# Feed-forward layers: earlier start of the first weight-sum loads, a new place for the activation sums, and hidden-block transposes moved one step ahead

A Trainium2 kernel in raw Bass, reviewed for correctness before it was run.

## The reference

~~~python
import math
import jax, jax.numpy as jnp
from jax import lax
import numpy as np
D_MODEL = 1024
BATCH = 1
SEQ = 256
DEPTH = 2
N_MIXERS = 2
N_CONV = (DEPTH + 1) // 2
N_ATTN = DEPTH // 2
CONV_WIDTH = 31
N_HEADS = 8
HEAD_DIM = D_MODEL // (2 * N_HEADS)
V_DIM = 2 * HEAD_DIM
Q_BLOCK = 128
NUM_BUCKETS = 32
MAX_EXACT = NUM_BUCKETS // 2
MAX_DISTANCE = 128
D_FF = int(math.ceil(8 * D_MODEL / 3 / 256) * 256)
PLE_DIM = 256
EPS = 1e-6
def rms_norm(x, g):
    xf = x.astype(jnp.float32)
    y = xf * lax.rsqrt(jnp.mean(xf * xf, axis=-1, keepdims=True) + EPS)
    return (y * g.astype(jnp.float32)).astype(x.dtype)
def layer_norm(x, g, b):
    xf = x.astype(jnp.float32)
    mu = jnp.mean(xf, axis=-1, keepdims=True)
    xc = xf - mu
    var = jnp.mean(xc * xc, axis=-1, keepdims=True)
    y = xc * lax.rsqrt(var + EPS) * g.astype(jnp.float32) + b.astype(jnp.float32)
    return y.astype(x.dtype)
def conformer_conv(x, w_pw1, b_pw1, dw_w, dw_b, ln_g, ln_b, w_pw2, b_pw2):
    a = x @ w_pw1 + b_pw1
    u = a[..., :D_MODEL] * jax.nn.sigmoid(a[..., D_MODEL:])
    u = lax.conv_general_dilated(
        u, dw_w[:, None, :].astype(u.dtype), window_strides=(1,),
        padding=[(CONV_WIDTH - 1, 0)],
        dimension_numbers=("NWC", "WIO", "NWC"),
        feature_group_count=D_MODEL) + dw_b
    u = jax.nn.silu(layer_norm(u, ln_g, ln_b))
    return u @ w_pw2 + b_pw2
def t5_bucket(dist):
    n = jnp.maximum(dist, 0)
    is_small = n < MAX_EXACT
    nf = jnp.maximum(n, 1).astype(jnp.float32)
    large = MAX_EXACT + (jnp.log(nf / MAX_EXACT) / math.log(MAX_DISTANCE / MAX_EXACT)
                         * (NUM_BUCKETS - MAX_EXACT)).astype(jnp.int32)
    large = jnp.minimum(large, NUM_BUCKETS - 1)
    return jnp.where(is_small, n, large)
def diff_attention(x, w_qkv, q_g, k_g, lq1, lk1, lq2, lk2, sub_g, w_o, rel_bias, lambda_init):
    B, S, _ = x.shape
    qkv = x @ w_qkv
    q, k, v = jnp.split(qkv, 3, axis=-1)
    q = rms_norm(q.reshape(B, S, N_HEADS, 2, HEAD_DIM), q_g) * (HEAD_DIM ** -0.5)
    k = rms_norm(k.reshape(B, S, N_HEADS, 2, HEAD_DIM), k_g)
    v = v.reshape(B, S, N_HEADS, V_DIM)
    q = jnp.transpose(q, (0, 2, 3, 1, 4))
    k = jnp.transpose(k, (0, 2, 3, 1, 4))
    v = jnp.transpose(v, (0, 2, 1, 3))
    lam = (jnp.exp(jnp.sum(lq1.astype(jnp.float32) * lk1.astype(jnp.float32)))
           - jnp.exp(jnp.sum(lq2.astype(jnp.float32) * lk2.astype(jnp.float32)))
           + lambda_init)
    n_blk = S // Q_BLOCK
    qb = jnp.moveaxis(q.reshape(B, N_HEADS, 2, n_blk, Q_BLOCK, HEAD_DIM), 3, 0)
    k_pos = jnp.arange(S, dtype=jnp.int32)
    def block(args):
        q_blk, bi = args
        q_pos = bi * Q_BLOCK + jnp.arange(Q_BLOCK, dtype=jnp.int32)
        dist = q_pos[:, None] - k_pos[None, :]
        bias = jnp.transpose(rel_bias[t5_bucket(dist)], (2, 0, 1)).astype(jnp.float32)
        logits = jnp.einsum('bhcqd,bhckd->bhcqk', q_blk, k).astype(jnp.float32)
        logits = logits + bias[None, :, None]
        logits = jnp.where(dist >= 0, logits, -jnp.inf)
        probs = jax.nn.softmax(logits, axis=-1)
        w = probs[:, :, 0] - lam * probs[:, :, 1]
        return jnp.einsum('bhqk,bhkd->bhqd', w.astype(v.dtype), v)
    outs = lax.map(block, (qb, jnp.arange(n_blk, dtype=jnp.int32)))
    o = jnp.transpose(outs, (1, 0, 3, 2, 4)).reshape(B, S, N_HEADS, V_DIM)
    o = rms_norm(o, sub_g) * (1.0 - lambda_init)
    return o.reshape(B, S, N_HEADS * V_DIM) @ w_o
def swiglu(x, w_gate, w_up, w_down):
    return (jax.nn.silu(x @ w_gate) * (x @ w_up)) @ w_down
def first_inputs(seed: int = 0) -> dict:
    key = jax.random.key(seed)
    ks = iter(jax.random.split(key, 64))
    f32 = jnp.float32
    def nrm(shape, scale):
        return jax.random.normal(next(ks), shape, f32) * scale
    def gain(shape):
        return 1.0 + nrm(shape, 0.05)
    D = D_MODEL
    return {
        "x": nrm((BATCH, SEQ, D), 1.0),
        "p": nrm((DEPTH, BATCH, SEQ, PLE_DIM), 1.0),
        "conv_norm_g": gain((N_CONV, D)),
        "conv_w_pw1": nrm((N_CONV, D, 2 * D), D ** -0.5),
        "conv_b_pw1": nrm((N_CONV, 2 * D), 0.02),
        "conv_dw_w": nrm((N_CONV, CONV_WIDTH, D), CONV_WIDTH ** -0.5),
        "conv_dw_b": nrm((N_CONV, D), 0.02),
        "conv_ln_g": gain((N_CONV, D)),
        "conv_ln_b": nrm((N_CONV, D), 0.02),
        "conv_w_pw2": nrm((N_CONV, D, D), D ** -0.5),
        "conv_b_pw2": nrm((N_CONV, D), 0.02),
        "attn_norm_g": gain((N_ATTN, D)),
        "attn_w_qkv": nrm((N_ATTN, D, 3 * D), D ** -0.5),
        "attn_q_norm_g": gain((N_ATTN, HEAD_DIM)),
        "attn_k_norm_g": gain((N_ATTN, HEAD_DIM)),
        "attn_lambda_q1": nrm((N_ATTN, HEAD_DIM), 0.1),
        "attn_lambda_k1": nrm((N_ATTN, HEAD_DIM), 0.1),
        "attn_lambda_q2": nrm((N_ATTN, HEAD_DIM), 0.1),
        "attn_lambda_k2": nrm((N_ATTN, HEAD_DIM), 0.1),
        "attn_sub_norm_g": gain((N_ATTN, V_DIM)),
        "attn_w_o": nrm((N_ATTN, D, D), D ** -0.5),
        "rel_bias": nrm((NUM_BUCKETS, N_HEADS), 0.5),
        "ffn_norm_g": gain((DEPTH, D)),
        "ffn_w_gate": nrm((DEPTH, D, D_FF), D ** -0.5),
        "ffn_w_up": nrm((DEPTH, D, D_FF), D ** -0.5),
        "ffn_w_down": nrm((DEPTH, D_FF, D), D_FF ** -0.5),
        "ple_norm_g": gain((DEPTH, D)),
        "ple_w_gate": nrm((DEPTH, D, D), D ** -0.5),
        "ple_w_proj": nrm((DEPTH, PLE_DIM, D), PLE_DIM ** -0.5),
    }
def first_block(x, p, conv_norm_g, conv_w_pw1, conv_b_pw1, conv_dw_w, conv_dw_b, conv_ln_g,
              conv_ln_b, conv_w_pw2, conv_b_pw2, attn_norm_g, attn_w_qkv, attn_q_norm_g,
              attn_k_norm_g, attn_lambda_q1, attn_lambda_k1, attn_lambda_q2, attn_lambda_k2,
              attn_sub_norm_g, attn_w_o, rel_bias, ffn_norm_g, ffn_w_gate, ffn_w_up, ffn_w_down,
              ple_norm_g, ple_w_gate, ple_w_proj):
    h = x
    for i in range(DEPTH):
        j = i // N_MIXERS
        if i % N_MIXERS == 0:
            u = rms_norm(h, conv_norm_g[j])
            h = h + conformer_conv(u, conv_w_pw1[j], conv_b_pw1[j], conv_dw_w[j], conv_dw_b[j],
                                   conv_ln_g[j], conv_ln_b[j], conv_w_pw2[j], conv_b_pw2[j])
        else:
            lambda_init = 0.8 - 0.6 * math.exp(-0.3 * i)
            u = rms_norm(h, attn_norm_g[j])
            h = h + diff_attention(u, attn_w_qkv[j], attn_q_norm_g[j], attn_k_norm_g[j],
                                   attn_lambda_q1[j], attn_lambda_k1[j], attn_lambda_q2[j],
                                   attn_lambda_k2[j], attn_sub_norm_g[j], attn_w_o[j],
                                   rel_bias, lambda_init)
        u = rms_norm(h, ffn_norm_g[i])
        h = h + swiglu(u, ffn_w_gate[i], ffn_w_up[i], ffn_w_down[i])
        gate = jax.nn.sigmoid(rms_norm(h, ple_norm_g[i]) @ ple_w_gate[i])
        h = h + gate * (p[i] @ ple_w_proj[i])
    return h
DEPTH_2 = 1
CHUNK = 64
SGU_BLOCK = 128
D_A = 1024
A_GROUPS = 8
A_GROUP_DIM = D_A // A_GROUPS
D_B = 1024
POOL_WINDOWS = (2, 4, 8, 16)
B_GROUPS = len(POOL_WINDOWS)
B_GROUP_DIM = D_B // B_GROUPS
D_C = 1024
CONV_WIDTH_2 = 3
N_BRANCH = 3
SPLIT_SIZES = (D_A, D_A, D_A, D_B, D_B, D_C, D_C, D_C, D_C, N_BRANCH * D_MODEL)
N_IN = sum(SPLIT_SIZES)
SPLIT_OFFSETS = tuple(int(o) for o in np.cumsum(SPLIT_SIZES)[:-1])
RMS_EPS = 1e-6
LN_EPS = 1e-5
def rmsnorm(x, g):
    xf = x.astype(jnp.float32)
    y = xf * lax.rsqrt(jnp.mean(xf * xf, axis=-1, keepdims=True) + RMS_EPS)
    return (y * g.astype(jnp.float32)).astype(x.dtype)
def layernorm(x, g, b):
    xf = x.astype(jnp.float32)
    mu = jnp.mean(xf, axis=-1, keepdims=True)
    var = jnp.mean(jnp.square(xf - mu), axis=-1, keepdims=True)
    y = (xf - mu) * lax.rsqrt(var + LN_EPS)
    return (y * g.astype(jnp.float32) + b.astype(jnp.float32)).astype(x.dtype)
def chunk_causal_mask():
    c = jnp.arange(SGU_BLOCK) // CHUNK
    return c[None, :] <= c[:, None]
def spatial_gating(u, v, w_s, b_s, ln_g, ln_b):
    bsz, s, _ = v.shape
    v = layernorm(v, ln_g, ln_b)
    vb = v.reshape(bsz, s // SGU_BLOCK, SGU_BLOCK, A_GROUPS, A_GROUP_DIM)
    w = jnp.where(chunk_causal_mask()[None], w_s, jnp.zeros_like(w_s))
    mixed = jnp.einsum('gij,bnjgc->bnigc', w, vb) + b_s.T[:, :, None]
    return u * mixed.reshape(bsz, s, D_A)
def multiscale_pool(p, w_g, b_g, scale):
    bsz, s, _ = p.shape
    pf = p.astype(jnp.float32)
    csum = jnp.cumsum(pf, axis=1)
    pos1 = jnp.arange(1, s + 1, dtype=jnp.int32)
    outs = []
    for k, win in enumerate(POOL_WINDOWS):
        sl = slice(k * B_GROUP_DIM, (k + 1) * B_GROUP_DIM)
        cg = csum[..., sl]
        shifted = jnp.pad(cg, ((0, 0), (win, 0), (0, 0)))[:, :s]
        count = jnp.minimum(pos1, win).astype(jnp.float32)[:, None]
        outs.append((cg - shifted) / count - pf[..., sl])
    d = jnp.concatenate(outs, axis=-1).astype(p.dtype)
    d = d.reshape(bsz, s, B_GROUPS, B_GROUP_DIM)
    y = jnp.einsum('bsgc,gcd->bsgd', d, w_g).reshape(bsz, s, D_B) + b_g
    return y * scale
def causal_depthwise_conv(h, w, b):
    s = h.shape[1]
    hp = jnp.pad(h, ((0, 0), (CONV_WIDTH_2 - 1, 0), (0, 0)))
    y = sum(w[k] * hp[:, k:k + s] for k in range(CONV_WIDTH_2))
    return y + b
def second_inputs(seed: int = 0) -> dict:
    key = jax.random.key(seed)
    ks = jax.random.split(key, 20)
    def nrm(k, shape, scale):
        return jax.random.normal(k, shape, jnp.float32) * scale
    L = DEPTH_2
    return {
        "x": nrm(ks[0], (BATCH, SEQ, D_MODEL), 1.0),
        "norm_g": 1.0 + nrm(ks[1], (L, D_MODEL), 0.05),
        "w_in": nrm(ks[2], (L, D_MODEL, N_IN), D_MODEL ** -0.5),
        "sgu_ln_g": 1.0 + nrm(ks[3], (L, D_A), 0.05),
        "sgu_ln_b": nrm(ks[4], (L, D_A), 0.02),
        "sgu_w": nrm(ks[5], (L, A_GROUPS, SGU_BLOCK, SGU_BLOCK), SGU_BLOCK ** -0.5),
        "sgu_b": 1.0 + nrm(ks[6], (L, A_GROUPS, SGU_BLOCK), 0.05),
        "pool_w": nrm(ks[7], (L, B_GROUPS, B_GROUP_DIM, B_GROUP_DIM), B_GROUP_DIM ** -0.5),
        "pool_b": nrm(ks[8], (L, D_B), 0.01),
        "pool_scale": 1.0 + nrm(ks[9], (L, D_B), 0.1),
        "conv_w": nrm(ks[10], (L, CONV_WIDTH_2, D_C), CONV_WIDTH_2 ** -0.5),
        "conv_b": nrm(ks[11], (L, D_C), 0.01),
        "w_branch_a": nrm(ks[12], (L, D_A, D_MODEL), D_A ** -0.5),
        "w_branch_b": nrm(ks[13], (L, D_B, D_MODEL), D_B ** -0.5),
        "w_branch_c": nrm(ks[14], (L, D_C, D_MODEL), D_C ** -0.5),
        "w_out": nrm(ks[15], (L, D_MODEL, D_MODEL), D_MODEL ** -0.5),
        "final_g": 1.0 + nrm(ks[16], (D_MODEL,), 0.05),
    }
def second_block(x, norm_g, w_in, sgu_ln_g, sgu_ln_b, sgu_w, sgu_b, pool_w, pool_b,
              pool_scale, conv_w, conv_b, w_branch_a, w_branch_b, w_branch_c,
              w_out, final_g):
    bsz, s, _ = x.shape
    for l in range(DEPTH_2):
        h = rmsnorm(x, norm_g[l])
        proj = jnp.einsum('bsd,dn->bsn', h, w_in[l])
        a_u, a_v, a_z, b_p, b_z, c_h, c_b, c_c, c_z, gate_logits = jnp.split(
            proj, SPLIT_OFFSETS, axis=-1)
        ya = spatial_gating(jax.nn.gelu(a_u), jax.nn.gelu(a_v), sgu_w[l], sgu_b[l],
                            sgu_ln_g[l], sgu_ln_b[l]) * jax.nn.silu(a_z)
        yb = multiscale_pool(b_p, pool_w[l], pool_b[l], pool_scale[l]) * jax.nn.silu(b_z)
        yc = c_b * causal_depthwise_conv(c_c * c_h, conv_w[l], conv_b[l]) * jax.nn.silu(c_z)
        gates = jax.nn.sigmoid(gate_logits.reshape(bsz, s, N_BRANCH, D_MODEL))
        merged = (gates[:, :, 0] * jnp.einsum('bsc,cd->bsd', ya, w_branch_a[l])
                  + gates[:, :, 1] * jnp.einsum('bsc,cd->bsd', yb, w_branch_b[l])
                  + gates[:, :, 2] * jnp.einsum('bsc,cd->bsd', yc, w_branch_c[l]))
        x = x + jnp.einsum('bsd,de->bse', merged, w_out[l])
    return rmsnorm(x, final_g)
def setup_inputs(seed=0):
    out = dict(first_inputs(seed))
    for name, value in second_inputs(seed + 1).items():
        if name != "x":
            out[name + "_2"] = value
    return out
def reference(
    x, p, conv_norm_g, conv_w_pw1, conv_b_pw1, conv_dw_w, conv_dw_b, conv_ln_g, conv_ln_b,
    conv_w_pw2, conv_b_pw2, attn_norm_g, attn_w_qkv, attn_q_norm_g, attn_k_norm_g,
    attn_lambda_q1, attn_lambda_k1, attn_lambda_q2, attn_lambda_k2, attn_sub_norm_g, attn_w_o,
    rel_bias, ffn_norm_g, ffn_w_gate, ffn_w_up, ffn_w_down, ple_norm_g, ple_w_gate, ple_w_proj,
    norm_g_2, w_in_2, sgu_ln_g_2, sgu_ln_b_2, sgu_w_2, sgu_b_2, pool_w_2, pool_b_2,
    pool_scale_2, conv_w_2, conv_b_2, w_branch_a_2, w_branch_b_2, w_branch_c_2, w_out_2,
    final_g_2,
):
    x = first_block(
        x, p, conv_norm_g, conv_w_pw1, conv_b_pw1, conv_dw_w, conv_dw_b, conv_ln_g, conv_ln_b,
        conv_w_pw2, conv_b_pw2, attn_norm_g, attn_w_qkv, attn_q_norm_g, attn_k_norm_g,
        attn_lambda_q1, attn_lambda_k1, attn_lambda_q2, attn_lambda_k2, attn_sub_norm_g,
        attn_w_o, rel_bias, ffn_norm_g, ffn_w_gate, ffn_w_up, ffn_w_down, ple_norm_g,
        ple_w_gate, ple_w_proj,
    )
    return second_block(
        x, norm_g_2, w_in_2, sgu_ln_g_2, sgu_ln_b_2, sgu_w_2, sgu_b_2, pool_w_2, pool_b_2,
        pool_scale_2, conv_w_2, conv_b_2, w_branch_a_2, w_branch_b_2, w_branch_c_2, w_out_2,
        final_g_2,
    )
_drawn_inputs = setup_inputs
def setup_inputs(seed=0):
    import zlib
    import numpy as np
    out = dict(_drawn_inputs(seed))
    spreads = {}
    factors = {'conv_b_pw1': 3.064,
     'conv_ln_b': 3.394,
     'attn_q_norm_g': 2.681,
     'attn_k_norm_g': 2.743,
     'attn_lambda_k2': 4.135,
     'ple_norm_g': 5.14,
     'sgu_ln_g_2': 8.0,
     'sgu_ln_b_2': 48.807,
     'sgu_b_2': 8.0,
     'pool_b_2': 8.0,
     'pool_scale_2': 3.62,
     'conv_b_2': 50.073,
     'attn_lambda_k1': 2.856}
    for name, (base, spread) in spreads.items():
        noise = np.random.default_rng([zlib.crc32(name.encode()), seed]).standard_normal(out[name].shape)
        drawn = base * np.exp(spread * noise) if base else spread * noise
        out[name] = __import__('jax').numpy.asarray(drawn.astype(out[name].dtype))
    for name, factor in factors.items():
        out[name] = (out[name] * factor).astype(out[name].dtype)
    return out
~~~

## The kernel before

This version passed the check below.

Parts that the change does not touch are left out, as marked.

~~~python
import math
from contextlib import ExitStack
import numpy as np
import concourse.bass as bass
from concourse import mybir
F32 = mybir.dt.float32
F32R = mybir.dt.float32r
I32 = mybir.dt.int32
ALU = mybir.AluOpType
ACT = mybir.ActivationFunctionType
AX = mybir.AxisListType.X
P = 128
SEQ, D = 256, 1024
TT = SEQ // P
KB = D // P
DFF = 2816
PLE = 256
TAPS = 31
HEADS = 8
HD = 64
NBUCKET = 32
EPS = 1e-6
LN_EPS_2 = 1e-5
LAMBDA_INIT = 0.8 - 0.6 * math.exp(-0.3)
NEG = -1e30
WINDOWS = (2, 4, 8, 16)
HALF = 2048
RAW, SPLIT = 4, 3
GU = DFF // 256
DIRECT = (1, 4)
BY_TILE = (2, 5)
PAIRED = (0, 3)
BLOCKS = ((0, 1), (1, 2), (2, 4), (4, 6), (6, 8))
STEPS = (0, 1, (2, 3), 4, (5, 6), 7, (8, 9), 10)
PAIRS = [s for s in STEPS if isinstance(s, tuple)]
NPAIR = len(PAIRS)
WITHIN = {(2, 3): (0, 1), (5, 6): (2, 4), (8, 9): (5, 7)}
BEHIND = {4: (3,), 7: (6,), 10: (9, 8, 10)}
TURNED = {(2, 3): (1, None), (5, 6): (2, 4), (8, 9): (5, 7), 1: (0,), 4: (3,), 7: (6,), 10: (9,)}
LAST_DOWN = BEHIND[10][-1]
FFN_ORDER = []
for _step in STEPS:
    if isinstance(_step, tuple):
        FFN_ORDER += [(_step, "B11"), (_step, "T1"), (_step, "T2"), (_step, "B22"), ("down", WITHIN[_step][0]),
                      (_step, "B21"), (_step, "T4"), ("down", WITHIN[_step][1]), (_step, "T3")]
    else:
        FFN_ORDER += [("gu", _step, 0), ("gu", _step, 1)] + [("down", i) for i in BEHIND.get(_step, ())]
FFN_AT = {key: o for o, key in enumerate(FFN_ORDER)}
STREAM = [("pw1", 8), ("proj0", 1), ("pw2", 4), ("ffn0", len(FFN_ORDER)), ("ple0", 4), ("qkv", 12), ("proj1", 1),
          ("wo", 4), ("ffn1", len(FFN_ORDER)), ("ple1", 4), ("av", 4), ("au", 4), ("az", 4), ("ga", 4), ("wa", 4),
          ("bp", 4), ("bz", 4), ("poolw", 1), ("gb", 4), ("wb", 4), ("cc", 16), ("gc", 4), ("wc", 4),
          ("wout", 4)]
G, NOP = {}, 0
for _name, _n in STREAM:
    G[_name] = NOP
    NOP += _n
def ffn_at(layer, *key):
    return G[f"ffn{layer}"] + FFN_AT[key]
SUM_OF_OP = {ffn_at(layer, p, name): (layer, p, name) for layer in range(2) for p in PAIRS
             for name in ("T1", "T2", "T3", "T4")}
PIECES = [o for o in range(NOP) if o not in SUM_OF_OP]
NPIECE = len(PIECES)
PIECE_OF = {o: p for p, o in enumerate(PIECES)}
B12_ROW = {(layer, p): NPIECE + NPAIR * layer + i for layer in range(2) for i, p in enumerate(PAIRS)}
SUM_SLOT = {"T1": 0, "T2": 1, "T3": 1, "T4": 2}
def pair_no(layer, p):
    return NPAIR * layer + PAIRS.index(p) + 1
MADE = []
for _layer in range(2):
# ... lines 70 to 74 left out
MADE_NO = {key: i + 1 for i, key in enumerate(MADE)}
PCOL, PCOLS = {}, 0
# ... lines 77 to 81 left out
CONV_PE = 4
PW_ORDER = (0, 4, 1, 5, 2, 6, 7, 3)
POOL_LO = (*range(2, 11), G["ple0"] + 1, G["ple1"] + 1)
PW_AT = {f: q for q, f in enumerate(PW_ORDER)}
PADDED = 288
LANE, QUADS, ROUNDS = 32, 4, 8
SPREAD = 4 * (ROUNDS - 1) + SEQ
HELD_PIECE = 13
def build(nc, ws, x_tok, p_feat, par, rows, lam_rows, rel, onehot, sgu_w, pool_m, toep, u_scr, out):
    ctx = ExitStack()
    with ctx:
        def sb(name, shape, dt=F32):
            return ctx.enter_context(nc.sbuf_tensor(name, shape, dt))
        def sem(name):
            return ctx.enter_context(nc.semaphore(name))
# ... lines 97 to 104 left out
        q_hi = sb("q_hi", [P, 4, 4, P], F32R)
        q_lo = sb("q_lo", [P, 4, 4, P], F32R)
        prm = sb("prm", [P, PCOLS])
        ident = sb("ident", [P, P])
# ... lines 109 to 116 left out
        NA = 17664
        arena = sb("arena", [P, NA])
        banks = [ctx.enter_context(nc.psum_tensor(f"bank{b}", [P, 512], F32)) for b in range(8)]
        def view(off, *dims):
            n = int(np.prod(dims))
            assert off + n <= NA
            v = arena[:, off:off + n]
            if len(dims) == 1:
                return v
            names = "abcd"[:len(dims)]
            return v.rearrange(f"p ({' '.join(names)}) -> p {' '.join(names)}",
                               **{c: d for c, d in zip(names, dims)})
        v_f = view(0, KB, SEQ)
        x_s = view(4336, TT, D)
# ... lines 131 to 140 left out
        row_b2 = view(8432, D)
        p_t0 = view(9456, 2, SEQ)
        sig = view(10480, 2, SEQ)
        wide = view(10992, 3, SEQ)
        y_part = wide[:, 0, :]
        y_sums = wide[:, 1, :]
        one_32nd = st[:, 86:87]
        y_diag = wide[:, 2, :].rearrange("p (t c) -> p t c", t=TT)
        pp = view(15616, TT, D)
        stage = view(0, 2, 512)
        stage_x = view(0, 4, 512)
        silu_t = view(1024, 2, 256)
        hids = [view(1536, 2, 256), view(3584, 2, 256), view(11264, 2, 256)]
        c_11, c_22, c_12 = view(2048, 512), view(2560, 512), view(3072, 512)
        sums = view(5120, 3, HALF)
        q_f32 = view(5120, 4, 4, P)
        x_f32 = view(9216, KB, SEQ)
        gate_t = view(2048, 2, 512)
        prod_t = view(3072, 2, 512)
        junk = view(4096, D)
        wt = view(1024, 2, 384)
        sq_o = view(1792, 2, P)
        oo = view(2048, TT, D)
        rec = view(4864, HEADS, 4)
        qk_t = arena[:, 5120:7168].rearrange("p (i t c) -> p i t c", i=2, t=TT)
        sq_t = view(0, TT, 512)
        qk_v = view(7168, 16)
        vv = view(7680, TT, D)
        q_f = view(9728, 4, SEQ)
        k_f = view(10752, 4, SEQ)
        toep_t = view(11776, HEADS, 384)
# ... lines 172 to 204 left out
        def S(name):
            if name not in ev:
                ev[name] = sem(name)
            return ev[name]
        def lo_ready(eng, g):
            if g == 0:
                eng.wait_ge(S("first_lo_b"), 1)
            elif g in POOL_LO:
                eng.wait_ge(S("lo_pool"), POOL_LO.index(g) + 1)
            else:
                eng.wait_ge(lo_done, g - len([p for p in POOL_LO if p < g]))
        def staged(key):
            if key[0] in PAIRED:
                m, n, t = key
                return x_f32[:, 4 * n:4 * n + 4, t * P:(t + 1) * P]
            v = stage_x[:, job_no[key], :] if key[0] == "x" else stage[:, job_no[key] % 2, :]
            return v.rearrange("p (k c) -> p k c", k=4)
        def operand(o):
            if o in SUM_OF_OP:
                return sums[:, SUM_SLOT[SUM_OF_OP[o][2]], :]
            return raw[:, PIECE_OF[o] % RAW, :]
        def loaded(eng, p):
            eng.wait_ge(raw_loaded[p % RAW], 16 * (p // RAW + 1))
        def operand_there(eng, o):
            if o in SUM_OF_OP:
                layer, p, name = SUM_OF_OP[o]
                sum_there(eng, layer, p, name)
            else:
                loaded(eng, PIECE_OF[o])
        def sum_there(eng, layer, p, name):
            n = pair_no(layer, p)
            if name == "T1":
                eng.wait_ge(S("t1_in"), 32 * n)
            elif name == "T4":
                eng.wait_ge(S("t4_in"), 32 * n)
            elif name == "T2":
                eng.wait_ge(S("t2"), n)
            else:
# ... lines 243 to 245 left out
        filled = {}
        jobs = {}
        job_no = {}
        block = ctx.enter_context(nc.Block())
        @block.sync
        def _(sp):
            for t in range(TT):
                sp.dma_start(h[:, t, :], x_tok[t * P:(t + 1) * P, :]).then_inc(S(f"ld_h{t}"), 16)
            sp.dma_start(prm[:, :], par).then_inc(S("ld_par"), 16)
            sp.dma_start(raw[:, 0, 0:D], ws[0][:, 0:D]).then_inc(S("raw_first"), 16)
            sp.dma_start(raw[:, 0, D:HALF], ws[0][:, D:HALF]).then_inc(raw_loaded[0], 16)
            for g in range(1, NPIECE):
                if g == RAW:
# ... lines 259 to 261 left out
                if g >= RAW:
                    old = PIECES[g - RAW]
                    lo_ready(sp, old)
                    for layer in range(2):
                        for p in PAIRS:
                            if old == ffn_at(layer, p, "B22"):
                                sum_there(sp, layer, p, "T2")
                            if old == ffn_at(layer, p, "B21"):
                                sum_there(sp, layer, p, "T3")
                if g == HELD_PIECE:
                    sp.wait_ge(S("ld_u0"), 128)
                sp.dma_start(raw[:, g % RAW, :], ws[g]).then_inc(raw_loaded[g % RAW], 16)
            for n_ in range(2):
                sp.wait_ge(S("out_ready_0"), n_ + 1)
# ... lines 276 to 283 left out
        def _(pe):
# ... lines 285 to 308 left out
            def passes(g, dst, a_hi, a_lo, t, ks, cols, first, last, wait_low):
                s = g % SPLIT
                for j, (a_part, w_part) in enumerate(((a_hi, w_hi), (a_lo, w_hi), (a_hi, w_lo))):
                    if j == 2 and wait_low:
                        lo_ready(pe, g)
                    for i, (k, c) in enumerate(zip(ks, cols)):
                        ins = pe.matmul(dst, tok(a_part, k, t), w_part[:, s, c],
                                        start=first and j == 0 and i == 0, stop=last and j == 2 and i == len(ks) - 1)
                return ins
            def wait_job(*keys):
                for key in keys:
                    pe.wait_ge(*jobs[key])
            def token_chunk(key, g0, a_hi, a_lo, ready=None, between=None, release=None, hooks={}, at=0):
                for a in range(2):
                    pe.wait_ge(hi_done, g0 + a + 1)
                    for t in range(TT):
# ... lines 325 to 333 left out
                        elif t == 1:
                            ins.then_inc(w_used, 1)
                        for step in hooks.get((a, t), ()):
                            step()
                    if a == 0 and between:
                        between()
            def transpose_job(key, src, wait, gain, direct=False):
                pe.wait_ge(*wait)
                n = job_no[key] = len(job_no)
                b = 2 + n % 2
                begin(b)
                for k in range(4):
                    ins = pe.transpose(banks[b][:, k * P:(k + 1) * P], src[:, k * P:(k + 1) * P], ident[:, :])
                if gain:
                    count["gain"] += 1
                    jobs[key] = (S("x_split"), count["gain"])
                end(("tr",) + key, b, ins, release=jobs[key] if direct else None)
                if not gain:
                    jobs[key] = released[b]
            def h_release(m, n):
                return lambda t: (S("h_done"), 4 * m + 2 * n + t + 1)
# ... lines 355 to 371 left out
            def projection(layer, g, bank, between=None):
                pe.wait_ge(S("p_split"), layer + 1)
                lo_ready(pe, g)
                for t in range(TT):
                    for n in range(2):
# ... lines 377 to 379 left out
            def feature_passes(key, g, b, release):
                pe.wait_ge(hi_done, g + 1)
                begin(b)
                for c in range(2):
                    for j, (w_part, x_part) in enumerate(((w_hi, x_hi), (w_hi, x_lo), (w_lo, x_hi))):
                        if c == 0 and j == 2:
                            lo_ready(pe, g)
                        for k in range(KB):
                            w = slice(k * 256 + c * P, k * 256 + (c + 1) * P)
# ... lines 389 to 391 left out
            def feature_piece(key, g, b, release=None, ready=None):
                lo_ready(pe, g)
                begin(b)
                for c in range(2):
# ... lines 396 to 406 left out
            def product(key, o, a_hi, a_lo, b, start, release):
                pe.wait_ge(hi_done, o + 1)
                begin(b)
                for j, (a_part, w_part) in enumerate(((a_hi, w_hi), (a_lo, w_hi), (a_hi, w_lo))):
                    if j == 2:
                        lo_ready(pe, o)
                    for k in range(4):
                        ins = pe.matmul(banks[b][:, :], a_part[:, k, :], w_part[:, o % SPLIT, k * 512:(k + 1) * 512],
# ... lines 415 to 417 left out
            def ffn(layer, m):
                g0 = G[f"ffn{layer}"]
                t_bank = 3
                def hidden_job(i):
                    begin(t_bank)
                    for t in range(TT):
# ... lines 424 to 427 left out
                    end(("tr", "hid", layer, i), t_bank, ins)
                    jobs[("hid", layer, i)] = released[t_bank]
                def down(i):
                    g = ffn_at(layer, "down", i)
                    first, last = i == 0, i == LAST_DOWN
                    wait_job(("hid", layer, i))
# ... lines 434 to 445 left out
                            elif n == 1 and t == 1:
                                ins.then_inc(w_used, 1)
                            if last and (n, t) in ((0, 1), (1, 0)):
                                h_job(m + 1, 0, n)
                t0, t1 = slice(0, P), slice(P, 2 * P)
                def of_x(k, t):
                    return x_hi[:, 4 * k:4 * k + 4, t], x_lo[:, 4 * k:4 * k + 4, t]
                def of_q(j):
                    return q_hi[:, j, :, :], q_lo[:, j, :, :]
                def single(i):
                    token_chunk(("gu", layer, i), ffn_at(layer, "gu", i, 0), x_hi, x_lo,
                                ready=ready_from(m) if i == 0 else None, at=1 if i > 1 else 0,
                                release=lambda t: (S("hidden"), MADE_NO[layer, i, t]),
                                between=(lambda: hidden_job(TURNED[i][0])) if i else None,
                                hooks=later(m, 1) if i == 0 else {})
                    for j, k in enumerate(BEHIND.get(i, ())):
                        if j:
                            hidden_job(k)
                        down(k)
                def pair(p):
                    one, two = p
                    n = pair_no(layer, p)
                    if n == NPAIR * layer + 1:
                        pe.wait_ge(S("q_lo"), layer + 1)
                    b1, b2, b4 = 0, 2, 1
                    turned, within = TURNED[p], WITHIN[p]
                    product(("p1", n), ffn_at(layer, p, "B11"), *of_x(0, t0), b1, True, (S("c_11"), 2 * n - 1))
                    hidden_job(turned[0])
                    product(("p5", n), ffn_at(layer, p, "T1"), *of_q(0), b4, True, (S("c_22"), 2 * n - 1))
                    product(("p6", n), ffn_at(layer, p, "T2"), *of_q(1), b1, False, (S("c_12"), 2 * n - 1))
                    if turned[1] is not None:
                        hidden_job(turned[1])
                    product(("p3", n), ffn_at(layer, p, "B22"), *of_q(2), b4, False, (S("c_12"), 2 * n))
                    down(within[0])
                    product(("p2", n), ffn_at(layer, p, "B21"), *of_x(1, t0), b2, True, (S("c_11"), 2 * n))
                    product(("p7", n), ffn_at(layer, p, "T4"), *of_q(3), b1, False, (S("c_22"), 2 * n))
                    down(within[1])
                    product(("p4", n), ffn_at(layer, p, "T3"), *of_x(1, t1), b1, False, (S("hidden"), MADE_NO[layer, one, 1]))
                for step in STEPS:
                    if isinstance(step, tuple):
                        pair(step)
                    else:
                        single(step)
            def ple(layer, m):
# ... lines 490 to 502 left out
            def x_job(n, t):
# ... lines 504 to 506 left out
                else:
                    pe.wait_ge(S("x_scaled_1"), n + 1)
                job_no[key] = len(job_no)
                for k in range(4):
                    ins = pe.transpose(banks[b][:, k * P:(k + 1) * P], x_s[:, t, n * 512 + k * P:n * 512 + (k + 1) * P],
                                       ident[:, :])
                count["gain"] += 1
                jobs[key] = (S("x_split"), count["gain"])
                end(("tr",) + key, b, ins, release=jobs[key])
            for n in range(2):
                for t in range(TT):
# ... lines 518 to 523 left out
            def first_piece():
                b = (0, 5)
                for n in range(2):
# ... lines 527 to 532 left out
                    pe.wait_ge(S("t_hi"), 2 * n + 2)
                    for j, (w_part, x_part) in enumerate(((w_hi, x_hi), (w_hi, x_lo), (w_lo, x_hi))):
                        if j == 1:
                            wait_job(("x", n, 0), ("x", n, 1))
# ... lines 537 to 583 left out
            pe.wait_ge(S("p_split"), 1)
            lo_ready(pe, G["proj0"])
            for n in range(2):
                projection_part(0, G["proj0"], (1, 4)[n], 0, n)
# ... lines 588 to 597 left out
            begin(2)
            for t, b in enumerate((3, 2)):
                end(("var", t), b, pe.matmul(banks[b][:, 0:1], y_sums[:, t * P:(t + 1) * P], one_32nd, start=True, stop=True),
                    release=(S("y_var"), t + 1))
# ... lines 602 to 604 left out
            for t in range(TT):
                ins = pe.matmul(banks[3][:, t * P:(t + 1) * P], ones[:, :], y_diag[:, t, :], start=True, stop=True)
            end("y_row", 3, ins, release=(S("scaled"), len(BLOCKS)))
            projection_part(0, G["proj0"], 6, 1, 1)
            keep_warm(6, 7)
            def z_ready(k):
                for i, (f0, f1) in enumerate(BLOCKS):
                    if k == f0:
                        pe.wait_ge(S("v_split"), i + 1)
            def by_feature(key, g0, release):
                for a in range(2):
                    lo_ready(pe, g0 + a)
                    s = (g0 + a) % SPLIT
                    for k in range(4):
# ... lines 619 to 650 left out
            def weights(hd):
                def go():
                    pe.wait_ge(S("w_mix"), hd + 1)
                    n = job_no[("w", hd)] = len(job_no)
                    b = 2 + n % 2
                    begin(b)
# ... lines 657 to 760 left out
            g = G["poolw"]
            lo_ready(pe, g)
            for w in range(4):
                pe.wait_ge(*filled[("pool", w)][3])
# ... lines 765 to 801 left out
        def _(pool):
# ... lines 803 to 874 left out
            pool.tensor_tensor(st[:, 84:86], st[:, 82:84], st2[:, 56:58], ALU.pow).then_inc(S("y_r"), 1)
            pool.wait_ge(S("v_split"), len(BLOCKS))
            biased(1)
            pool.wait_ge(S("h_done"), 4)
            pool.wait_ge(S("toep_out"), 16)
            pool.dma_start(toep_t[:, :, 0:SEQ], bass.AP(toep.tensor, P - 1, [[383, P], [P * 384, HEADS], [1, SEQ]])) \
                .then_inc(S("ld_toep"), 16)
            pool.dma_start(toep_t[:, :, SEQ:384], bass.AP(toep.tensor, 2 * P - 1, [[383, P], [P * 384, HEADS], [1, P]])) \
                .then_inc(S("ld_toep"), 16)
            def h_factor(m):
                pool.wait_ge(S("h_ss"), 4 * m + 4)
                c = 4 * (m % 2)
                link(pool.tensor_tensor(st[:, 8:10], st[:, c:c + 2], st[:, c + 2:c + 4], ALU.add))
                link(pool.tensor_scalar(st2[:, 58:60], st[:, 8:10], 1.0 / D, EPS, ALU.mult, ALU.add))
                pool.tensor_tensor(st2[:, 2 * m:2 * m + 2], st2[:, 58:60], st2[:, 56:58], ALU.pow).then_inc(S("r_done"), 1)
            def input_sums(m):
                layer = PAIRED.index(m)
                for n_ in range(2):
                    for t in range(TT):
                        freed(pool, ("tr", m, n_, t))
                a11, a12 = x_f32[:, 0:4, 0:P], x_f32[:, 4:8, 0:P]
                a21, a22 = x_f32[:, 0:4, P:2 * P], x_f32[:, 4:8, P:2 * P]
                link(pool.tensor_tensor(q_f32[:, 0, :, :], a21, a22, ALU.subtract))
                link(pool.tensor_tensor(q_f32[:, 1, :, :], q_f32[:, 0, :, :], a11, ALU.subtract))
                link(pool.tensor_tensor(q_f32[:, 2, :, :], q_f32[:, 1, :, :], a12, ALU.add))
                pool.tensor_tensor(q_f32[:, 3, :, :], a11, a21, ALU.subtract).then_inc(S("q_sums"), 1)
                pool.wait_ge(S("q_hi"), layer + 1)
                pool.wait_ge(S("q_sums"), layer + 1)
                pool.tensor_tensor(flat4(q_lo), flat4(q_f32), flat4(q_hi).bitcast(F32), ALU.subtract).then_inc(S("q_lo"), 1)
            def flat4(z):
                return z.rearrange("p i k c -> p (i k c)")
            def weight_sums(layer):
                for i, p in enumerate(PAIRS):
                    n = pair_no(layer, p)
                    b12 = ws[B12_ROW[layer, p]]
                    if i:
                        lo_ready(pool, ffn_at(layer, PAIRS[i - 1], "T1"))
                        sum_there(pool, layer, PAIRS[i - 1], "T2")
                    else:
                        pool.wait_ge(S("q_lo"), layer + 1)
                    pool.dma_start(sums[:, 0, :], ws[PIECE_OF[ffn_at(layer, p, "B11")]]).then_inc(S("t1_in"), 16)
                    if i:
                        lo_ready(pool, ffn_at(layer, PAIRS[i - 1], "T4"))
                    else:
                        for n_ in range(2):
                            for t in range(TT):
                                pool.wait_ge(*jobs[(PAIRED[layer], n_, t)])
                    pool.dma_start(sums[:, 2, :], b12).then_inc(S("t4_in"), 16)
                    pool.wait_ge(S("t1_in"), 32 * n - 16)
                    pool.dma_start(sums[:, 0, :], b12, accum_op=ALU.add).then_inc(S("t1_in"), 16)
                    pool.wait_ge(S("t4_in"), 32 * n - 16)
                    pool.dma_start(sums[:, 2, :], ws[PIECE_OF[ffn_at(layer, p, "B22")]], accum_op=ALU.add)                         .then_inc(S("t4_in"), 16)
            h_factor(0)
            input_sums(0)
            weight_sums(0)
            low(G["ple0"] + 1)
            h_factor(1)
            h_factor(2)
            for n_ in range(4):
                pool.wait_ge(S("qk_ss"), 2 * n_ + 2)
                c = slice(16 + 16 * (n_ % 2), 32 + 16 * (n_ % 2))
                link(pool.tensor_scalar(qk_v, st[:, c], 1.0 / HD, EPS, ALU.mult, ALU.add))
                pool.tensor_tensor(st2[:, c], qk_v, st2[:, 56:57].to_broadcast([P, 16]), ALU.pow).then_inc(S("qk_r"), 1)
            for n_ in range(2):
                pool.wait_ge(S("o_ss"), 8 * n_ + 8)
                c = slice(16 + 8 * n_, 24 + 8 * n_)
                link(pool.tensor_scalar(st2[:, c], st[:, 48 + 8 * n_:56 + 8 * n_], 1.0 / P, EPS, ALU.mult, ALU.add))
                pool.tensor_tensor(st2[:, c], st2[:, c], st2[:, 56:57].to_broadcast([P, 8]), ALU.pow).then_inc(S("o_r"), 1)
            pool.wait_ge(S("h_done"), 16)
            pool.dma_start(ln_row, bcast(rows, 1, 2)).then_inc(S("ld_sgu"), 16)
            pool.dma_start(sgu_t, sgu_w).then_inc(S("ld_sgu"), 16)
            h_factor(3)
            input_sums(3)
            weight_sums(1)
            low(G["ple1"] + 1)
            h_factor(4)
            h_factor(5)
            pool.wait_ge(S("ld_sgu"), 32)
            pool.wait_ge(S("lo_pool"), len(POOL_LO))
            pool.wait_ge(S("r_done"), 6)
            pool.memset(sgu_t[HD:P, :, 0:HD], 0.0).then_inc(S("sgu_masked"), 1)
            pool.wait_ge(S("h_done"), 24)
            pool.dma_start(pm, pool_m).then_inc(S("ld_pm"), 16)
            pool.wait_ge(S("sgu_ready"), 2)
            pool.dma_start(pool_row, bcast(rows, 3, 2)).then_inc(S("ld_pool"), 16)
            for t in range(TT):
                for q in range(2):
                    freed(pool, ("mixed", t, q))
# ... lines 963 to 971 left out
        def _(act):
# ... lines 973 to 1014 left out
            def ffn(layer, m, gname):
                g0 = G[f"ffn{layer}"]
                def hidden_hi(i):
                    bank, _ = take(act, ("tr", "hid", layer, i))
                    k0 = (2 * i) % KB
# ... lines 1020 to 1028 left out
                def single(i):
                    g = ffn_at(layer, "gu", i, 0)
                    ahead(g)
                    while left:
                        left.pop()()
                    if i:
                        hidden_hi(TURNED[i][0])
                        ahead(g + 1)
                    else:
                        act.wait_ge(S("r_done"), m + 1)
                    for t in range(TT):
                        bank, _ = take(act, (("gu", layer, i), t))
                        gated(i, t, bank[:, 0:256])
                        if i == 0 and t == 0:
                            ahead(g + 1)
                    if i == 0:
                        act.wait_ge(S("q_sums"), layer + 1)
                        act.activation(q_hi.rearrange("p i k c -> p (i k c)"), q_f32.rearrange("p i k c -> p (i k c)"),
                                       ACT.Copy).then_inc(S("q_hi"), 1)
                    for j, k in enumerate(BEHIND.get(i, ())):
                        if j:
                            hidden_hi(k)
                        ahead(ffn_at(layer, "down", k))
                def pair(p):
                    one, two = p
                    n, o = pair_no(layer, p), ffn_at(layer, p, "B11")
                    turned = TURNED[p]
                    ahead(o)
                    bank, _ = take(act, ("p1", n))
                    act.activation(c_11, bank[:, :], ACT.Copy).then_inc(S("c_11"), 1)
                    ahead(o + 1)
                    hidden_hi(turned[0])
                    bank, _ = take(act, ("p5", n))
                    act.activation(c_22, bank[:, :], ACT.Copy).then_inc(S("c_22"), 1)
                    ahead(o + 2)
                    if turned[1] is not None:
                        hidden_hi(turned[1])
                    bank, _ = take(act, ("p6", n))
                    act.activation(c_12, bank[:, :], ACT.Copy).then_inc(S("c_12"), 1)
# ... lines 1068 to 1201 left out
            for t, n_ in ((0, 0), (0, 1)):
                bank, free = take(act, ("proj", 0, t, n_))
                act.activation(pp[:, t, n_ * 512:(n_ + 1) * 512], bank[:, :], ACT.Copy).then_inc(free, 1)
            for i, (f0, f1) in enumerate(BLOCKS):
                act.wait_ge(S("scaled"), i + 1)
                for f in range(f0, f1):
# ... lines 1208 to 1439 left out
        def _(dve):
# ... lines 1441 to 1457 left out
            def rsqrt(src, v, yy, tmp, scale, eps, done, fill={}):
# ... lines 1459 to 1464 left out
                steps += [lambda i: tt(tmp[i], yy[i], yy[i], ALU.mult),
                          lambda i: stt(out=tmp[i], in0=v[i], scalar=-0.5, in1=tmp[i], op0=ALU.mult, op1=ALU.mult),
                          lambda i: stt(out=yy[i], in0=tmp[i], scalar=1.5, in1=yy[i], op0=ALU.add, op1=ALU.mult)] * 3
                at = [0] * len(src)
                for j, step in enumerate(steps):
                    for i in range(len(src)):
                        if j:
                            dve.wait_ge(dve_step, at[i])
                        ins = step(i)
                        if j == len(steps) - 1 and i == len(src) - 1:
                            ins.then_inc(done, 1)
                        else:
# ... lines 1477 to 1479 left out
                    if j in fill:
                        fill[j]()
                if len(src) > 1:
                    dve.wait_ge(dve_step, n[0])
            hi_count = [0]
            stage_read = [0, 0]
            split_count = [0]
            def gain_block(key, gain):
                bank, free = take(dve, ("tr",) + key)
                s = job_no[key] % 2
                if stage_read[s] and key[0] != "x" and key[0] not in PAIRED:
                    dve.wait_ge(S("x_split"), stage_read[s])
                dve.tensor_tensor(staged(key),
# ... lines 1493 to 1526 left out
            def ffn(layer, m, gname):
                g0 = G[f"ffn{layer}"]
                def hidden_lo(i):
                    bank, free = take(dve, ("tr", "hid", layer, i))
                    k0 = (2 * i) % KB
                    hi_count[0] += 1
                    dve.wait_ge(S("t_hi"), hi_count[0])
                    dve.tensor_tensor(z_lo[:, k0:k0 + 2, :], bank[:, :].rearrange("p (k s) -> p k s", k=2),
                                      z_hi[:, k0:k0 + 2, :].bitcast(F32), ALU.subtract).then_inc(free, 1)
                def gated(i, t, up):
                    n = MADE_NO[layer, i, t]
                    dve.wait_ge(S("silu"), n)
                    dve.scalar_tensor_tensor(out=hids[i % 3][:, t, :], in0=up, scalar=st2[:, 2 * m + t:2 * m + t + 1],
                                             in1=silu_t[:, n % 2, :], op0=ALU.mult, op1=ALU.mult).then_inc(S("hidden"), 1)
                left = []
                def second_sum(p):
                    n = pair_no(layer, p)
                    if PAIRS.index(p):
                        lo_ready(dve, ffn_at(layer, PAIRS[PAIRS.index(p) - 1], "T3"))
                    sum_there(dve, layer, p, "T1")
                    g = PIECE_OF[ffn_at(layer, p, "B22")]
                    loaded(dve, g)
                    dve.tensor_tensor(sums[:, 1, :], sums[:, 0, :], raw[:, g % RAW, :], ALU.add).then_inc(S("t2"), 1)
                def third_sum(p):
                    n = pair_no(layer, p)
                    lo_ready(dve, ffn_at(layer, p, "T2"))
                    g = PIECE_OF[ffn_at(layer, p, "B21")]
                    loaded(dve, g)
                    dve.tensor_tensor(sums[:, 1, :], sums[:, 1, :], raw[:, g % RAW, :], ALU.add).then_inc(S("t3"), 1)
                def single(i):
                    g = ffn_at(layer, "gu", i, 0)
                    ahead(g)
                    while left:
                        left.pop()()
                    if i:
                        hidden_lo(TURNED[i][0])
                        ahead(g + 1)
                    for t in range(TT):
                        bank, _ = take(dve, (("gu", layer, i), t))
                        gated(i, t, bank[:, 256:512])
                        if i == 0 and t == 0:
                            ahead(g + 1)
                    after = STEPS[STEPS.index(i) + 1] if i < GU - 1 else None
                    if isinstance(after, tuple):
                        second_sum(after)
                    for j, k in enumerate(BEHIND.get(i, ())):
                        if j:
                            hidden_lo(k)
                        ahead(ffn_at(layer, "down", k))
                def pair(p):
                    one, two = p
                    n, o = pair_no(layer, p), ffn_at(layer, p, "B11")
                    turned = TURNED[p]
                    ahead(o)
                    hidden_lo(turned[0])
                    ahead(o + 1)
                    ahead(o + 2)
                    if turned[1] is not None:
                        hidden_lo(turned[1])
                    p_53, _ = take(dve, ("p3", n))
                    dve.wait_ge(S("c_12"), 2 * n - 1)
                    dve.tensor_tensor(c_12, p_53[:, :], c_12, ALU.subtract).then_inc(S("c_12"), 1)
                    ahead(o + 3)
# ... lines 1590 to 1679 left out
            def taps_on_vector(f, side):
                last = [0, 0]
                dve.wait_ge(S("u"), PW_AT[f] + 1)
                if f:
                    dve.wait_ge(S("conv"), f)
                sums = (banks[6][:, 0:SEQ], banks[6][:, SEQ:2 * SEQ])
                for tap in range(TAPS):
                    if tap in side:
                        side[tap]()
                    c, shifted, w = tap % 2, u_pad[:, slot[f], tap:tap + SEQ], col("dw_w", f * TAPS + tap)
                    if tap == 0:
                        ins = dve.tensor_scalar(sums[0], shifted, w, col("dw_b", f), ALU.mult, ALU.add)
                    elif tap == 1:
                        ins = dve.tensor_scalar(sums[1], shifted, w, None, ALU.mult)
                    else:
                        dve.wait_ge(dve_step, last[c])
                        ins = dve.scalar_tensor_tensor(out=y_odd[:, f % 2, :] if tap == TAPS - 2 else sums[c], in0=shifted, scalar=w, in1=sums[c],
                                                       op0=ALU.mult, op1=ALU.add)
                    n[0] += 1
                    ins.then_inc(dve_step, 1)
                    last[c] = n[0]
                dve.wait_ge(dve_step, n[0])
                dve.tensor_tensor(y[:, f, :], sums[0], y_odd[:, f % 2, :], ALU.add).then_inc(S("conv"), 1)
            gated(0)
            taps_on_vector(0, {13: lambda: gated(4), 28: lambda: gated(1)})
# ... lines 1705 to 1741 left out
            scaled(4)
            for i in range(2, len(BLOCKS)):
                v_split(i)
            ahead(G["pw2"] + 1)
# ... lines 1746 to 2048 left out
def kernel(**inputs):
# ... lines 2050 to 2114 left out
    features("q_g", np.tile(a["attn_q_norm_g"][0], 2))
    features("k_g", np.tile(a["attn_k_norm_g"][0], 2))
# ... lines 2117 to 2138 left out
    args = [nc.dram_tensor(k, v.shape, F32, kind="ExternalInput").ap() for k, v in arrays.items()]
    toep = nc.dram_tensor("toep", (HEADS, P, 384), F32).ap()
    u_scr = nc.dram_tensor("u_scr", (4, P, PADDED), F32).ap()
    out = nc.dram_tensor("out_0", (SEQ, D), F32, kind="ExternalOutput").ap()
# ... lines 2143 to 2146 left out
~~~

## The change

The change shortens the waits around the first paired step of each feed-forward layer. It moves `q_f32` out of `sums` slot 0 into slot 1, so that the load of B11 can start as soon as the norm factor is known, and the accumulation of B12 into T1 without waiting for the activation sums to be split. The tensor engine's wait on `q_lo` moves behind the first product, which does not use the sums, and the vector engine takes a `q_lo` wait before it first overwrites slot 1. At the end of the layer, each remaining hidden block is transposed one down-projection earlier, so that its split overlaps matmuls.

~~~diff
--- before.py
+++ after.py
@@ -152,9 +152,9 @@
         silu_t = view(1024, 2, 256)
         hids = [view(1536, 2, 256), view(3584, 2, 256), view(11264, 2, 256)]
         c_11, c_22, c_12 = view(2048, 512), view(2560, 512), view(3072, 512)
         sums = view(5120, 3, HALF)
-        q_f32 = view(5120, 4, 4, P)
+        q_f32 = view(7168, 4, 4, P)
         x_f32 = view(9216, KB, SEQ)
         gate_t = view(2048, 2, 512)
         prod_t = view(3072, 2, 512)
         junk = view(4096, D)
@@ -457,21 +457,22 @@
                                 ready=ready_from(m) if i == 0 else None, at=1 if i > 1 else 0,
                                 release=lambda t: (S("hidden"), MADE_NO[layer, i, t]),
                                 between=(lambda: hidden_job(TURNED[i][0])) if i else None,
                                 hooks=later(m, 1) if i == 0 else {})
-                    for j, k in enumerate(BEHIND.get(i, ())):
-                        if j:
-                            hidden_job(k)
+                    behind = BEHIND.get(i, ())
+                    for j, k in enumerate(behind):
+                        if j + 1 < len(behind):
+                            hidden_job(behind[j + 1])
                         down(k)
                 def pair(p):
                     one, two = p
                     n = pair_no(layer, p)
-                    if n == NPAIR * layer + 1:
-                        pe.wait_ge(S("q_lo"), layer + 1)
                     b1, b2, b4 = 0, 2, 1
                     turned, within = TURNED[p], WITHIN[p]
                     product(("p1", n), ffn_at(layer, p, "B11"), *of_x(0, t0), b1, True, (S("c_11"), 2 * n - 1))
                     hidden_job(turned[0])
+                    if n == NPAIR * layer + 1:
+                        pe.wait_ge(S("q_lo"), layer + 1)
                     product(("p5", n), ffn_at(layer, p, "T1"), *of_q(0), b4, True, (S("c_22"), 2 * n - 1))
                     product(("p6", n), ffn_at(layer, p, "T2"), *of_q(1), b1, False, (S("c_12"), 2 * n - 1))
                     if turned[1] is not None:
                         hidden_job(turned[1])
@@ -886,10 +887,22 @@
                 c = 4 * (m % 2)
                 link(pool.tensor_tensor(st[:, 8:10], st[:, c:c + 2], st[:, c + 2:c + 4], ALU.add))
                 link(pool.tensor_scalar(st2[:, 58:60], st[:, 8:10], 1.0 / D, EPS, ALU.mult, ALU.add))
                 pool.tensor_tensor(st2[:, 2 * m:2 * m + 2], st2[:, 58:60], st2[:, 56:58], ALU.pow).then_inc(S("r_done"), 1)
-            def input_sums(m):
-                layer = PAIRED.index(m)
+            def flat4(z):
+                return z.rearrange("p i k c -> p (i k c)")
+            def second_part(name, layer, p):
+                n = pair_no(layer, p)
+                if name == "T1":
+                    pool.wait_ge(S("t1_in"), 32 * n - 16)
+                    pool.dma_start(sums[:, 0, :], ws[B12_ROW[layer, p]], accum_op=ALU.add).then_inc(S("t1_in"), 16)
+                else:
+                    pool.wait_ge(S("t4_in"), 32 * n - 16)
+                    pool.dma_start(sums[:, 2, :], ws[PIECE_OF[ffn_at(layer, p, "B22")]], accum_op=ALU.add) \
+                        .then_inc(S("t4_in"), 16)
+            def first_sums(m):
+                layer, p = PAIRED.index(m), PAIRS[0]
+                pool.dma_start(sums[:, 0, :], ws[PIECE_OF[ffn_at(layer, p, "B11")]]).then_inc(S("t1_in"), 16)
                 for n_ in range(2):
                     for t in range(TT):
                         freed(pool, ("tr", m, n_, t))
                 a11, a12 = x_f32[:, 0:4, 0:P], x_f32[:, 4:8, 0:P]
@@ -897,36 +910,28 @@
                 link(pool.tensor_tensor(q_f32[:, 0, :, :], a21, a22, ALU.subtract))
                 link(pool.tensor_tensor(q_f32[:, 1, :, :], q_f32[:, 0, :, :], a11, ALU.subtract))
                 link(pool.tensor_tensor(q_f32[:, 2, :, :], q_f32[:, 1, :, :], a12, ALU.add))
                 pool.tensor_tensor(q_f32[:, 3, :, :], a11, a21, ALU.subtract).then_inc(S("q_sums"), 1)
+                second_part("T1", layer, p)
                 pool.wait_ge(S("q_hi"), layer + 1)
                 pool.wait_ge(S("q_sums"), layer + 1)
                 pool.tensor_tensor(flat4(q_lo), flat4(q_f32), flat4(q_hi).bitcast(F32), ALU.subtract).then_inc(S("q_lo"), 1)
-            def flat4(z):
-                return z.rearrange("p i k c -> p (i k c)")
+                for n_ in range(2):
+                    for t in range(TT):
+                        pool.wait_ge(*jobs[(m, n_, t)])
+                pool.dma_start(sums[:, 2, :], ws[B12_ROW[layer, p]]).then_inc(S("t4_in"), 16)
+                second_part("T4", layer, p)
             def weight_sums(layer):
-                for i, p in enumerate(PAIRS):
-                    n = pair_no(layer, p)
-                    b12 = ws[B12_ROW[layer, p]]
-                    if i:
-                        lo_ready(pool, ffn_at(layer, PAIRS[i - 1], "T1"))
-                        sum_there(pool, layer, PAIRS[i - 1], "T2")
-                    else:
-                        pool.wait_ge(S("q_lo"), layer + 1)
+                for before, p in zip(PAIRS, PAIRS[1:]):
+                    lo_ready(pool, ffn_at(layer, before, "T1"))
+                    sum_there(pool, layer, before, "T2")
                     pool.dma_start(sums[:, 0, :], ws[PIECE_OF[ffn_at(layer, p, "B11")]]).then_inc(S("t1_in"), 16)
-                    if i:
-                        lo_ready(pool, ffn_at(layer, PAIRS[i - 1], "T4"))
-                    else:
-                        for n_ in range(2):
-                            for t in range(TT):
-                                pool.wait_ge(*jobs[(PAIRED[layer], n_, t)])
-                    pool.dma_start(sums[:, 2, :], b12).then_inc(S("t4_in"), 16)
-                    pool.wait_ge(S("t1_in"), 32 * n - 16)
-                    pool.dma_start(sums[:, 0, :], b12, accum_op=ALU.add).then_inc(S("t1_in"), 16)
-                    pool.wait_ge(S("t4_in"), 32 * n - 16)
-                    pool.dma_start(sums[:, 2, :], ws[PIECE_OF[ffn_at(layer, p, "B22")]], accum_op=ALU.add)                         .then_inc(S("t4_in"), 16)
+                    lo_ready(pool, ffn_at(layer, before, "T4"))
+                    pool.dma_start(sums[:, 2, :], ws[B12_ROW[layer, p]]).then_inc(S("t4_in"), 16)
+                    second_part("T1", layer, p)
+                    second_part("T4", layer, p)
             h_factor(0)
-            input_sums(0)
+            first_sums(0)
             weight_sums(0)
             low(G["ple0"] + 1)
             h_factor(1)
             h_factor(2)
@@ -943,9 +948,9 @@
             pool.wait_ge(S("h_done"), 16)
             pool.dma_start(ln_row, bcast(rows, 1, 2)).then_inc(S("ld_sgu"), 16)
             pool.dma_start(sgu_t, sgu_w).then_inc(S("ld_sgu"), 16)
             h_factor(3)
-            input_sums(3)
+            first_sums(3)
             weight_sums(1)
             low(G["ple1"] + 1)
             h_factor(4)
             h_factor(5)
@@ -1044,11 +1049,12 @@
                     if i == 0:
                         act.wait_ge(S("q_sums"), layer + 1)
                         act.activation(q_hi.rearrange("p i k c -> p (i k c)"), q_f32.rearrange("p i k c -> p (i k c)"),
                                        ACT.Copy).then_inc(S("q_hi"), 1)
-                    for j, k in enumerate(BEHIND.get(i, ())):
-                        if j:
-                            hidden_hi(k)
+                    behind = BEHIND.get(i, ())
+                    for j, k in enumerate(behind):
+                        if j + 1 < len(behind):
+                            hidden_hi(behind[j + 1])
                         ahead(ffn_at(layer, "down", k))
                 def pair(p):
                     one, two = p
                     n, o = pair_no(layer, p), ffn_at(layer, p, "B11")
@@ -1542,8 +1548,10 @@
                 def second_sum(p):
                     n = pair_no(layer, p)
                     if PAIRS.index(p):
                         lo_ready(dve, ffn_at(layer, PAIRS[PAIRS.index(p) - 1], "T3"))
+                    else:
+                        dve.wait_ge(S("q_lo"), layer + 1)
                     sum_there(dve, layer, p, "T1")
                     g = PIECE_OF[ffn_at(layer, p, "B22")]
                     loaded(dve, g)
                     dve.tensor_tensor(sums[:, 1, :], sums[:, 0, :], raw[:, g % RAW, :], ALU.add).then_inc(S("t2"), 1)
@@ -1568,11 +1576,12 @@
                             ahead(g + 1)
                     after = STEPS[STEPS.index(i) + 1] if i < GU - 1 else None
                     if isinstance(after, tuple):
                         second_sum(after)
-                    for j, k in enumerate(BEHIND.get(i, ())):
-                        if j:
-                            hidden_lo(k)
+                    behind = BEHIND.get(i, ())
+                    for j, k in enumerate(behind):
+                        if j + 1 < len(behind):
+                            hidden_lo(behind[j + 1])
                         ahead(ffn_at(layer, "down", k))
                 def pair(p):
                     one, two = p
                     n, o = pair_no(layer, p), ffn_at(layer, p, "B11")
~~~

## The check

The check is the build for the chip, then a run in the instruction-level simulator with its race detector on. The run must end, and the outputs must be finite and agree with the reference within bounds. The ways it can end:

A. it passes
B. a data race: two accesses to the same memory (SBUF, PSUM or DRAM) that nothing orders, a PSUM bank conflict among them
C. a semaphore race: a wait that different increments can meet, or an increment or clear that is not ordered with a wait and can change what the wait sees
D. deadlock or hang: instructions wait on each other for ever, whether the build finds the cycle, the simulator stops, or the run times out
E. NaN or inf turns up in an output or on the way
F. wrong values: finite, but they differ from the reference by more than the check allows
G. a read of memory that was never written or still holds another tile's data, or an access out of bounds
H. the build refuses the kernel: no space, an operand or instruction that the hardware rules do not allow, or a check of the builder such as low-precision accumulation
I. the chip stops the program with an error

## The review, before the run

**Arena overlap.** `sums` covers 5120 to 11264: slot 0 is 5120–7168, slot 1 is 7168–9216 and slot 2 is 9216–11264. The new `q_f32 = view(7168, 4, 4, P)` is 2048 wide and fills slot 1 exactly. `x_f32` still fills slot 2. Nothing written during the activation sums touches slot 0 any more.

**Slot 1, `q_f32` against T2.**
- Pool writes `q_f32`. ACT reads it for `q_hi`, and Pool reads it for `q_lo`.
- The next writer is DVE in `second_sum`, which now has `dve.wait_ge(S("q_lo"), layer + 1)` for the first pair.
- `q_lo` is incremented by Pool's last reader, which itself waited on `q_hi`, so both readers are ordered before the write.
- Later pairs keep the `lo_ready(... "T3")` wait.

**Slot 0, the early DMA.** This place deserves the least trust. `first_sums` issues `pool.dma_start(sums[:, 0, :], ...)` with no wait of its own.
- Its only guard is `h_factor(m)`, which waits `h_ss >= 4 * m + 4`, so all four blocks of the new `h` exist.
- In layer 0, earlier users of the range such as `x_s` (4336–6384) and the convolution buffers feed pw2, hence `h`. Pool has also waited `h_done >= 4` and `toep_out`.
- In layer 1 an earlier user is `qk_t` (5120–7168). It is consumed before `wo`, hence before `h_ss` reaches 16.
- Between `h_ss` and the end of the transposes, the visible live views are `x_f32`, `pp` and, in layer 0, `toep_t`. None reaches slot 0.

**Slot 1, earlier contents.** `row_b2` (8432–9456), `qk_v` and `vv` are now overwritten earlier than before. Each feeds `h` before the same `h_ss` wait, and the `freed` waits come on top. Some convolution and attention views are in lines left out, which leaves a small doubt.

**Slot 2.** The B12 load still follows the `q_sums` wait and the four `jobs[(m, n_, t)]` waits, so every reader of `x_f32` is finished.

**Counts on `t1_in` and `t4_in`.** Each pair adds 16 and then 16. For n = 1 the accumulate waits 16 and consumers wait 32. For n = 4 these are 112 and 128. `weight_sums` now covers pairs 2 and 3 only, and `first_sums` covers pair 1, so each layer still adds 96. The accumulating DMA waits for the plain one in `second_part`, as the Trainium skill's "DMA: Bandwidth & Descriptors" requires.

**PE's later `q_lo` wait.** Product p1 uses `of_x(0, t0)` only. The first `of_q` operand is in p5, after the wait. `c_11` is written earlier, but 2048–2560 has no other user at that time.

**Hidden blocks behind step 10.**
- PE now runs hidden 8, down 9, hidden 10, down 8, down 10. Hidden 9 is still turned inside the chunk.
- ACT and DVE use the same order: 8, `ahead(down 9)`, 10, `ahead(down 8)`, `ahead(down 10)`. The `t_hi` order stays 9, 8, 10 on both.
- The `z_hi` and `z_lo` slots are i % 4: 9 in slot 1, 8 in slot 0, 10 in slot 2. Their previous users 5, 4 and 6 have had their down matmuls earlier in PE order.
- `hids` slots 2 and 1 hold blocks 8 and 10. Both are written before the loop, including the work in `left`.
- Bank 3 passes through 9, 8, 10 as before. Each `begin(t_bank)` needs DVE's release of the block before, which DVE reaches first.
- With one entry in `BEHIND` (steps 4 and 7) the new loop does nothing extra.

**Deadlock.** `ahead(down 9)` can need at most weight slots that PE frees before or at down 9, and hidden 8 needs no new weights. The same holds one step later for hidden 10. The DVE wait on `q_lo` adds no cycle. Pool needs only the transposes freed, ACT's `q_hi` from `single(0)`, and its own DMA. Before the change T1 itself was behind `q_lo`.

**Numerics, shapes and build.** The sums, products and down order (9, 8, 10) are unchanged, so the arithmetic is the same. `q_f32` keeps its shape, the arena bound holds, and `flat4` is defined before use.

Chances: A 0.90, B 0.045, C 0.01, D 0.02, E 0.005, F 0.01, G 0.005, H 0.004, I 0.001.

Forecast: A

## The result

The version passed the check. It also gave the right result on a Trainium2 chip.

## Which parts matter

Each of these was run through the same check:

- the change without its part at lines 461 to 469 (from `for j, k in enumerate(BEHIND.get(i, ())):`) of the kernel before: passed the check

## Why

The version passed the check, and it also gave the right result on a Trainium2 chip. The points below are read from the code. No run removed one of these orderings alone.

**Slot 1 of `sums`.** `q_f32 = view(7168, 4, 4, P)` covers 7168 to 9216, which is exactly slot 1 of `sums = view(5120, 3, HALF)`. Before the change `q_f32` lay in slot 0, and Pool waited for `q_lo` before it loaded B11 there. T1 being complete therefore implied that nobody still read `q_f32`.

That implication is gone. `first_sums` issues both T1 transfers before its `q_lo` instruction. `second_sum` writes slot 1 on DVE, and `sum_there(dve, layer, p, "T1")` no longer protects it.

The new `dve.wait_ge(S("q_lo"), layer + 1)` does. The `q_lo` increment comes from Pool's last read of `q_f32`, and that instruction waited on `q_hi`, ACT's read. Without this line, DVE could have written T2 over `q_f32` while Pool was still reading it (not run).

**Slot 0.** The first B11 load has no wait of its own; it follows `pool.wait_ge(S("h_ss"), 4 * m + 4)` in `h_factor`. The threshold is 4 for `m = 0` and 16 for `m = 3`. The visible earlier users of 5120 to 7168 are `x_s` in part and, before layer 1, layer 0's last T1 and `qk_t`. All belong to work that must finish before that `h` exists. Had any buffer in that range been live between the norm statistics and the transposes, the load could have overwritten it. The visible views live there (`x_f32`, `pp` and, in layer 0, `toep_t`) lie elsewhere.

**Slot 2.** `x_f32` fills slot 2. The B12 load still comes after the `q_sums` wait and after `pool.wait_ge(*jobs[(m, n_, t)])` for all four blocks. Moving it up beside the T1 load could have overwritten `x_f32` while the sums and splits read it (not run).

**DMA counts.** Each pair adds 16 and 16 to `t1_in`. The accumulating DMA waits for `32 * n - 16`, and readers wait for `32 * n`. For the first pair of layer 1, `n = 4`, so the waits are 112 and 128. `first_sums` handles one pair and `weight_sums` two, so each layer still adds 96. An accumulate issued without the first wait could have read slot 0 before B11 landed.

**PE's `q_lo` wait.** Product p1 takes `of_x(0, t0)`. The first `of_q` operand is in p5, and the wait stands just before it.

**Transposes one step ahead.** After step 10, PE runs hidden 8, down 9, hidden 10, down 8, down 10. The z columns start at `(2 * i) % KB`: 2 for block 9, 0 for block 8 and 4 for block 10. A transpose moved ahead therefore never lands on the block that the next down reads. The columns' previous blocks, 5, 4 and 6, have their downs earlier in PE order. ACT and DVE split in the same order, 9, 8, 10, so bank 3 and `t_hi` stay in step.

**The run with a part left out.** Without the part at lines 461 to 469, PE keeps the old loop and the early `q_lo` wait, while ACT and DVE keep the new order. There PE runs down 9 before hidden 8, while ACT and DVE wait for hidden 8 before `ahead(down 9)`. That version passed, so down 9 cannot have needed that particular `ahead` call. The three loops thus need not match for the kernel to end, and neither PE edit is needed for correctness.

**Not settled.** The bodies of `ahead`, `begin` and `take`, and the producer of `h_ss`, are in lines left out. The chain behind `h_ss` rests on the pass with the race detector on.

## On a chip

The chip run already gave the right result, but one correct run cannot show that every accumulating DMA would be ordered under other timing. The Trainium skill's "DMA: Bandwidth & Descriptors" says an accumulate reads its destination and writes it later with nothing holding the bytes in between, so the order of each accumulate after its plain load rests on the `t1_in` and `t4_in` waits in `second_part`.

## The review in hindsight

The forecast was right. The deciding step was to place `q_f32` on slot 1 exactly and find that its next writer "now has `dve.wait_ge(S("q_lo"), layer + 1)` for the first pair", with `q_lo` standing for the last read. It also checked the unguarded B11 load against `h_factor`'s wait, and the accumulate counts with real numbers.

Two steps were thinner. "`ahead(down 9)` can need at most weight slots that PE frees before or at down 9" was stated about a function whose body is left out. The run without the PE part supports a related point: down 9's weights do not depend on that call. For slot 0 before layer 1, the review named only `qk_t`. Layer 0's own last T1 also lay there, guarded by the same `h_ss` chain.

## What to carry to other kernels

When a buffer moves so that a load can start earlier, list the orderings that the old late load gave for free. Here T1's completion used to imply that `q_lo` was done, and the new DVE wait replaces that implication. Check the new place against every view of the same bytes, and keep the wait between a plain DMA and the accumulating DMA on the same bytes. When a producer step is moved one trip ahead, work out its ring index with numbers and confirm that it differs from every one still to be read.
